# A change to a kernel

A Trainium2 kernel in raw Bass. Each change is traced through the code before it is run; then its result is given, and at the end why.

## The inputs

From the reference program:

~~~python
D_MODEL = 1024
BATCH = 1
SEQ = 512
DEPTH = 1
CHUNK = 64
DN_HEADS = 8
DN_HEAD_DIM = 128
DN_WIDTH = DN_HEADS * DN_HEAD_DIM
CONV_WIDTH = 4
AT_HEADS = 8
AT_HEAD_DIM = 64
AT_WIDTH = AT_HEADS * AT_HEAD_DIM
LEFT_CHUNKS = 8
BAND = LEFT_CHUNKS + 1
REL_CLIP = 256
N_EXPERTS = 64
TOP_K = 6
EXPERT_DIM = 256
SHARED_DIM = 256
ROUTED_SCALE = 2.5
MOE_BLOCK = 128
ALPHA = (2 * DEPTH) ** 0.25
BETA_INIT = (8 * DEPTH) ** -0.25
LN_EPS = 1e-5
RMS_EPS = 1e-6
L2_EPS = 1e-6
NEG_INF = -1e30
_IN_SPLITS = (DN_WIDTH, DN_WIDTH, DN_WIDTH, DN_WIDTH, DN_HEADS, DN_HEADS,
              AT_WIDTH, AT_WIDTH, AT_WIDTH, D_MODEL, D_MODEL)
IN_COLS = sum(_IN_SPLITS)
SPLIT_POINTS = tuple(int(v) for v in np.cumsum(_IN_SPLITS)[:-1])
kernel_name = "hybrid_deltanet_chunkattn_moe_deepnorm"
_drawn_inputs = setup_inputs
def setup_inputs(seed: int = 0) -> dict:
    key = jax.random.key(seed)
    ks = jax.random.split(key, 24)
    L, D = DEPTH, D_MODEL
    nrm = jax.random.normal
    dt = jnp.exp(jax.random.uniform(ks[4], (L, DN_HEADS)) * (math.log(0.1) - math.log(0.001))
                 + math.log(0.001))
    return {
        'x': nrm(ks[0], (BATCH, SEQ, D), jnp.float32),
        'w_in': nrm(ks[1], (L, D, IN_COLS), jnp.float32) * D ** -0.5,
        'conv_w': nrm(ks[2], (L, CONV_WIDTH, 3 * DN_WIDTH), jnp.float32) * CONV_WIDTH ** -0.5,
        'a_log': jnp.log(jax.random.uniform(ks[3], (L, DN_HEADS), jnp.float32, 1.0, 16.0)),
        'dt_bias': dt + jnp.log(-jnp.expm1(-dt)),
        'dn_norm_w': 1.0 + 0.02 * nrm(ks[5], (L, DN_HEAD_DIM), jnp.float32),
        'rel_table': 0.5 * nrm(ks[6], (L, AT_HEADS, 2 * REL_CLIP + 1), jnp.float32),
        'w_branch_a': nrm(ks[7], (L, DN_WIDTH, D), jnp.float32) * DN_WIDTH ** -0.5,
        'w_branch_b': nrm(ks[8], (L, AT_WIDTH, D), jnp.float32) * AT_WIDTH ** -0.5,
        'w_out': nrm(ks[9], (L, D, D), jnp.float32) * D ** -0.5 * BETA_INIT,
        'ln1_g': 1.0 + 0.02 * nrm(ks[10], (L, D), jnp.float32),
        'ln1_b': 0.02 * nrm(ks[11], (L, D), jnp.float32),
        'router_w': nrm(ks[12], (L, D, N_EXPERTS), jnp.float32) * D ** -0.5,
        'router_bias': 0.01 * nrm(ks[13], (L, N_EXPERTS), jnp.float32),
        'expert_w_gate_up': nrm(ks[14], (L, N_EXPERTS, D, 2 * EXPERT_DIM), jnp.float32) * D ** -0.5,
        'expert_w_down': nrm(ks[15], (L, N_EXPERTS, EXPERT_DIM, D), jnp.float32)
                         * EXPERT_DIM ** -0.5 * BETA_INIT,
        'shared_w_gate_up': nrm(ks[16], (L, D, 2 * SHARED_DIM), jnp.float32) * D ** -0.5,
        'shared_w_down': nrm(ks[17], (L, SHARED_DIM, D), jnp.float32) * SHARED_DIM ** -0.5 * BETA_INIT,
        'ln2_g': 1.0 + 0.02 * nrm(ks[18], (L, D), jnp.float32),
        'ln2_b': 0.02 * nrm(ks[19], (L, D), jnp.float32),
    }
def setup_inputs(seed=0):
    import zlib
    import numpy as np
    out = dict(_drawn_inputs(seed))
    spreads = {}
    factors = {'dn_norm_w': 2.776, 'ln2_g': 2.908, 'ln2_b': 2.842}
    for name, (base, spread) in spreads.items():
        noise = np.random.default_rng([zlib.crc32(name.encode()), seed]).standard_normal(out[name].shape)
        drawn = base * np.exp(spread * noise) if base else spread * noise
        out[name] = __import__('jax').numpy.asarray(drawn.astype(out[name].dtype))
    for name, factor in factors.items():
        out[name] = (out[name] * factor).astype(out[name].dtype)
    return out
~~~

## The kernel

This version passes the check below. Parts that the changes do not touch are left out, as marked.

~~~python
import itertools
from contextlib import ExitStack
import concourse.bass as bass
from concourse import mybir
F32 = mybir.dt.float32
F32R = mybir.dt.float32r
BF16 = mybir.dt.bfloat16
I32 = mybir.dt.int32
ALU = mybir.AluOpType
ACT = mybir.ActivationFunctionType
AX = mybir.AxisListType
P = 128
D = 1024
SEQ = 512
KC = D // P
TT = SEQ // P
HEADS = 8
CONV = 4
LEVELS = 7
# ... lines 20 to 25 left out
NE = 64
TOPK = 6
ED = 256
BLK = 64
NBLK = SEQ // BLK
MAXOVER = SEQ * TOPK // BLK
GROUP = 4
# ... lines 33 to 54 left out
class Memory:
    def __init__(self, nc, ctx):
        self.nc, self.ctx, self.allocated = nc, ctx, []
    def sb(self, name, shape, dt=F32):
        return self.ctx.enter_context(self.nc.sbuf_tensor(name, shape, dt))
    def sem(self, name):
        self.allocated.append(self.nc.alloc_semaphore(name))
        return self.allocated[-1]
# ... lines 63 to 66 left out
        mem = Memory(nc, ctx)
# ... lines 68 to 70 left out
def setup_phase(nc, mem, T, ps, x, w_in, conv_w, a_log, dt_bias, dn_norm_w):
# ... lines 72 to 88 left out
    ident, upper, ones = T["ident"], T["upper"], T["ones"]
    xs, xT, GT = T["x"], T["xT"], T["GT"]
# ... lines 91 to 96 left out
    with nc.Block() as block:
        @block.sync
        def _(sp):
            for t in range(TT):
                sp.dma_start(xs[:, t, :], x[0, t * P:(t + 1) * P, :]).then_inc(x_in[t], 16)
# ... lines 102 to 105 left out
        def _(pool):
            steps = 0
            nc.gpsimd.memset(ones[:, :], 1.0).then_inc(pool_step, 1)
            nc.gpsimd.memset(ident[:, :], 0.0).then_inc(pool_step, 1)
# ... lines 110 to 114 left out
            nc.gpsimd.affine_select(out=ident[:, :], in_=ident[:, :], compare_op=ALU.not_equal, fill=1.0,
                                    base=0, pattern=[[-1, P]], channel_multiplier=1).then_inc(const_ready, 1)
            nc.gpsimd.affine_select(out=upper[:, :], in_=ones[:, :], compare_op=ALU.is_ge, fill=0.0,
                                    base=0, pattern=[[1, P]], channel_multiplier=-1).then_inc(const_ready, 1)
            for l in range(LEVELS):
                b = 1 << l
                half = masks[:, l, :].rearrange("p (m r) -> p m r", r=2 * b)[:, :, b:2 * b]
                pool.wait_ge(pool_step, steps)
                nc.gpsimd.memset(half, 1.0).then_inc(pool_step, 1)
                pool.wait_ge(pool_step, steps + 1)
                nc.gpsimd.affine_select(out=half, in_=half, compare_op=ALU.is_ge, fill=0.0, base=0,
                                        pattern=[[-2 * b, P // (2 * b)], [0, b]],
                                        channel_multiplier=1).then_inc(pool_step, 1)
                pool.wait_ge(pool_step, steps + 2)
                nc.gpsimd.affine_select(out=half, in_=half, compare_op=ALU.is_ge, fill=0.0, base=b - 1,
                                        pattern=[[2 * b, P // (2 * b)], [0, b]],
                                        channel_multiplier=-1).then_inc(pool_step, 1)
                steps += 3
        @block.tensor
        def _(pe):
# ... lines 135 to 160 left out
            nc.tensor.transpose(ps[7][:, 0:96], cw_rows[:, :], ident[0:96, 0:96]).then_inc(cw_psum, 1)
# ... lines 162 to 173 left out
            nc.tensor.transpose(ps[7][0:HEADS * TT, 0:P], gw[:, 0, :], ident[:, :]).then_inc(gc_psum, 1)
# ... lines 175 to 202 left out
        def _(dve):
# ... lines 204 to 216 left out
            nc.vector.tensor_tensor(v(1), a_in, row(0), ALU.add).then_inc(gates_dve, 1)
# ... lines 218 to 221 left out
            nc.vector.tensor_scalar(gw[:, 3, :], gw[:, 3, :], 1.0, None, ALU.add).then_inc(gates_dve, 1)
            dve.wait_ge(gates_act, 4)
            nc.vector.scalar_tensor_tensor(out=gw[:, 2, :], in0=gw[:, 1, :], scalar=0.0, in1=gw[:, 5, :],
                                           op0=ALU.max, op1=ALU.add).then_inc(gates_dve, 1)
# ... lines 226 to 228 left out
            nc.vector.tensor_scalar(gw[:, 0, :], gw[:, 0, :], 1.0, None, ALU.add).then_inc(gates_dve, 1)
# ... lines 230 to 240 left out
            nc.vector.tensor_tensor(gw[:, 1, :], gw[:, 5, :], gw[:, 0, :], ALU.subtract).then_inc(gates_dve, 1)
            dve.wait_ge(gc_psum, 1)
            nc.vector.tensor_copy(T["gcT"][:, :], ps[7][0:HEADS * TT, 0:P]).then_inc(gc_ready, 1)
def delta_phase(nc, mem, T, ps, w_in, rel_table, rel_scratch, gc_rows, sums):
    S = mem.sem
# ... lines 246 to 267 left out
    y_ready = mem.sems("y_ready", LEVELS)
    z_psum = mem.sems("z_psum", LEVELS - 1)
# ... lines 270 to 288 left out
    ident, upper, masks = T["ident"], T["upper"], T["masks"]
# ... lines 290 to 322 left out
    on = mem.sb("on", [P, TT, P])
# ... lines 324 to 340 left out
    with nc.Block() as block:
# ... lines 342 to 387 left out
        def _(pe):
# ... lines 389 to 423 left out
            def body(h, fillers):
# ... lines 425 to 464 left out
                block_products(ps[6], lambda part, n: XT[part, n, :], lambda part, n: ident[part, part]).then_inc(x_psum, 1)
                fill(1)
                for l in range(1, LEVELS - 1):
# ... lines 468 to 475 left out
                    pe.wait_ge(y_ready[l], now)
# ... lines 477 to 480 left out
                    block_products(ps[2], lambda part, n: XT[part, n, :], lambda part, n: Y[part, n, :]).then_inc(z_psum[l], 1)
# ... lines 482 to 491 left out
                pe.wait_ge(y_ready[LEVELS - 1], now)
# ... lines 493 to 535 left out
        def _(pool):
            for part in halves:
                nc.gpsimd.tensor_copy(unit[part, :], ident[part, part]).then_inc(blocks_ready, 1)
# ... lines 539 to 560 left out
        def _(act):
# ... lines 562 to 582 left out
            def body(h, last):
# ... lines 584 to 600 left out
                for l in range(1, LEVELS - 1):
                    act.wait_ge(y_psum[l], now)
                    nc.scalar.copy(Y[:, :, :], packed(ps[7])).then_inc(y_ready[l], 1)
# ... lines 604 to 608 left out
                nc.scalar.copy(Y[halves[1], :, :], packed(ps[7], halves[1])).then_inc(y_ready[LEVELS - 1], 1)
# ... lines 610 to 638 left out
        def _(dve):
            def tap(g, k, head1, first=False):
# ... lines 641 to 648 left out
                else:
                    nc.vector.scalar_tensor_tensor(out=ch[:, g, k:SEQ], in0=bank[:, 0:SEQ - k], scalar=w,
                                                   in1=ch[:, g, k:SEQ], op0=ALU.mult, op1=ALU.add).then_inc(tap_done[g][k], 1)
# ... lines 652 to 673 left out
            def body(h, last):
# ... lines 675 to 683 left out
                nc.vector.tensor_scalar(co[:, 0, :], ssq[:, TT:2 * TT], L2_EPS, None, ALU.add).then_inc(coef[0], 1)
# ... lines 685 to 702 left out
                nc.vector.tensor_tensor(XT[:, :, :], all_packed(unit[:, :]), LO[:, 0, :, :], ALU.subtract).then_inc(xt_ready[0], 1)
# ... lines 704 to 713 left out
                nc.vector.tensor_scalar(qterm[:, :], ssq[:, 0:TT], RMS_EPS * P * P, RMS_EPS * P * P * L2_EPS,
                                        ALU.mult, ALU.add).then_inc(qterm_ready, 1)
                for l in range(1, LEVELS - 1):
                    dve.wait_ge(z_psum[l], now)
                    dve.wait_ge(x_ready[l - 1], now)
                    nc.vector.tensor_tensor(X[:, :, :], X[:, :, :], packed(ps[2]), ALU.subtract).then_inc(x_ready[l], 1)
                    dve.wait_ge(zt_psum[l], now)
                    dve.wait_ge(xt_ready[l - 1], now)
                    if l < LEVELS - 2:
                        nc.vector.tensor_tensor(XT[:, :, :], XT[:, :, :], packed(ps[3]), ALU.subtract).then_inc(xt_ready[l], 1)
                    else:
                        nc.vector.tensor_tensor(XF[halves[0], :, 0:HB], XT[halves[0], :, :], packed(ps[3], halves[0]),
                                                ALU.subtract)
                        nc.vector.tensor_tensor(XF[halves[1], :, HB:P], XT[halves[1], :, :], packed(ps[3], halves[1]),
                                                ALU.subtract).then_inc(xt_ready[l], 1)
# ... lines 729 to 738 left out
                for n in range(TT):
                    if n < TT - 1:
# ... lines 741 to 743 left out
                        else:
                            dve.wait_ge(s_ready[n - 1], now)
                            nc.vector.scalar_tensor_tensor(out=St[:, n % 2, :], in0=St[:, (n - 1) % 2, :],
                                                           scalar=hc[:, 4, n:n + 1], in1=ps[6][:, 0:P],
                                                           op0=ALU.mult, op1=ALU.add).then_inc(s_ready[n], 1)
# ... lines 749 to 753 left out
                nc.vector.tensor_tensor(osq[:, 1, :], osq[:, 0, :], qterm[:, :], ALU.add).then_inc(osum_ready, 1)
# ... lines 755 to 763 left out
def attention_phase(nc, mem, T, ps, w_in, w_a):
    S = mem.sem
# ... lines 766 to 780 left out
    ident, xT, aoT = T["ident"], T["xT"], T["aoT"]
# ... lines 782 to 795 left out
    with nc.Block() as block:
# ... lines 797 to 896 left out
        def _(act):
# ... lines 898 to 909 left out
            def weights(j, kt):
                for e in range(2):
# ... lines 912 to 915 left out
                    nc.scalar.copy(PT[:, kt % 2, e, kt * P:SEQ], ps[4 + e][:, kt * P:SEQ]).then_inc(pt_ready[e], 1)
# ... lines 917 to 940 left out
        def _(dve):
            def biased(j, n):
                L = (n + 1) * P
                count = TT * j + turn_of(n) + 1
                for e in range(2):
# ... lines 946 to 948 left out
                    nc.vector.tensor_tensor(rows_of(j, e, n), ps[2 + e][:, 0:L], bias[:, 2 * j + e, 0:L][:, ::-1],
                                            ALU.add).then_inc(sc_ready[e], 1)
# ... lines 951 to 975 left out
def mix_phase(nc, mem, T, ps, w_in, w_a, w_b, w_out, ln_g, ln_b, x1_rows, router_w, router_bias, ws_gu):
    at = T["at"]
# ... lines 978 to 983 left out
    st_done, ag_done, ln_ln, ln_rs, ln_m, ln_done = T["ln_sems"]
# ... lines 985 to 994 left out
    xs, xT, dnT, aoT, ident, upper, eps = (T[n] for n in ("x", "xT", "dnT", "aoT", "ident", "upper", "eps"))
    w_t, aoh, aol = T["w_t"], T["aoh"], T["aol"]
# ... lines 997 to 1001 left out
    g_row, b_row = (aoT[:, 2 * k:2 * k + 2, :].rearrange("p a n -> p (a n)") for k in range(2))
# ... lines 1003 to 1011 left out
    stats, mv, brow, top, topi, topf, place, tok, wk, wsum = (at(n, s, "end", o, dt) for n, s, o, dt in (
# ... lines 1013 to 1023 left out
    HALF = D // 2
    TURNS = KC // 2
    ROUND = 1.5 * 2.0 ** 23
    EACH = TOPK // PARTS
# ... lines 1028 to 1035 left out
    def sync(sp):
# ... lines 1037 to 1060 left out
        sp.dma_start(g_row, ln_g.partition_broadcast(P)).then_inc(ln_in, 16)
# ... lines 1062 to 1064 left out
        sp.wait_ge(prod, tile_of(TURNS - 1, 1, 1))
        load_out(wo_low, 0)
        T["load_gu"](sp, 2, 2)
        sp.wait_ge(prod, tile_of(TURNS - 1, 1, 2))
        T["load_gu"](sp, 0, 0)
        T["load_gu"](sp, 1, 1)
        sp.wait_ge(prod, tile_of(TURNS - 1, 1, 3))
# ... lines 1072 to 1079 left out
    def tensor(pe):
# ... lines 1081 to 1130 left out
        pe.wait_ge(merged, 2 * TURNS)
# ... lines 1132 to 1176 left out
    def scalar(act):
        def high(i, p, k, first=False):
# ... lines 1179 to 1182 left out
        def permute(t):
# ... lines 1184 to 1186 left out
            nc.scalar.copy(x_cols[t % 2].rearrange("p (c q) -> p c q", c=KC),
                           xs[:, t, :].rearrange("p (q c) -> p c q", c=KC)).then_inc(permuted, 1)
        def copy_x1(t, half):
            act.wait_ge(x1t_psum, 2 * t + half + 1)
            nc.scalar.copy(xT[:, half * KC // 2:(half + 1) * KC // 2, tile(t)],
                           ps[2 * t + half][:, :].rearrange("p (c n) -> p c n", n=P)).then_inc(x1t_ready, 1)
        def body(i, first=False, last=False):
# ... lines 1194 to 1205 left out
        body(0, first=True)
# ... lines 1207 to 1209 left out
        act.wait_ge(merged, 2 * TURNS)
        for t in range(TT):
            nc.scalar.preload_act_table_set(LN_EXP)
            act.wait_ge(ag_done, t + 1)
            nc.scalar.activation(mv[:, t, 2:3], mv[:, t, 1:2], ACT.Ln, bias=eps[:, 2:3]).then_inc(ln_ln, 1)
            act.wait_ge(ln_ln, t + 1)
            nc.scalar.activation(mv[:, t, 3:4], mv[:, t, 2:3], ACT.Exp, scale=-0.5).then_inc(ln_rs, 1)
# ... lines 1217 to 1222 left out
            nc.scalar.activation(score[:, t, :], ps[2 * t][:, 0:NE], ACT.Sigmoid).then_inc(sc_done, 1)
# ... lines 1224 to 1231 left out
    def gpsimd(pool):
        nc.gpsimd.tensor_copy(aoh[:, :, :].bitcast(F32R), aoT[:, :, :]).then_inc(aoh_ready, 1)
        pool.wait_ge(aoh_ready, 1)
        nc.gpsimd.tensor_tensor(aol[:, :, :].bitcast(F32R), aoT[:, :, :], aoh[:, :, :], ALU.subtract).then_inc(ao_split, 1)
        nc.gpsimd.iota(iota_e[:, :], pattern=[[1, P]], base=0, channel_multiplier=0,
                       allow_small_or_imprecise_dtypes=True).then_inc(gs, 1)
        nc.gpsimd.iota(tok[:, :], pattern=[[P, TT]], base=-int(OOB), channel_multiplier=1,
                       allow_small_or_imprecise_dtypes=True).then_inc(gs, 1)
        for h in range(4):
            of_h = spread[:, 16 * h:16 * h + 16].rearrange("p (l r) -> p l r", r=4)
            for r0, r1, first in ((h, 4, 0), (0, h, 16 * (4 - h))):
                if r0 < r1:
                    nc.gpsimd.iota(of_h[:, :, r0:r1], pattern=[[1, 4], [16, r1 - r0]], base=4 * h + first,
                                   channel_multiplier=0, allow_small_or_imprecise_dtypes=True).then_inc(gs, 1)
        nc.gpsimd.tensor_tensor(strict[:, :], upper[:, :], ident[:, :], ALU.subtract).then_inc(gs, 1)
# ... lines 1247 to 1249 left out
    def vector(dve):
# ... lines 1251 to 1255 left out
        def low(i, p, k, first=False):
# ... lines 1257 to 1259 left out
            nc.vector.tensor_tensor(w_lo[:, k % 2, 0:n, :].bitcast(F32R), full,
                                    w_hi[:, k % 2, 0:n, :], ALU.subtract).then_inc(lo_ready, 1)
        def body(i, last=False):
            for p in range(2):
# ... lines 1264 to 1272 left out
                nc.vector.tensor_tensor(mT[:, 2 * i + p, :], sg[:, p, 0, :], sg[:, p, 1, :], ALU.add).then_inc(merged, 1)
        def normalise(t):
            dve.wait_ge(mix_psum, t + 1)
            for half in range(2):
                of = slice(half * HALF, (half + 1) * HALF)
                nc.vector.scalar_tensor_tensor(out=xs[:, t, of], in0=xs[:, t, of], scalar=ALPHA, in1=ps[2 * t + half][:, :],
                                               op0=ALU.mult, op1=ALU.add).then_inc(z_done, 1)
            for half in range(2):
                dve.wait_ge(z_done, 2 * t + half + 1)
                nc.vector.bn_stats(stats[:, t, half, :], xs[:, t, half * HALF:(half + 1) * HALF]).then_inc(st_done, 1)
            dve.wait_ge(st_done, 2 * t + 2)
            nc.vector.bn_aggr(mv[:, t, 0:2], stats[:, t, :, :]).then_inc(ag_done, 1)
# ... lines 1285 to 1287 left out
            nc.vector.scalar_tensor_tensor(out=xs[:, t, :], in0=xs[:, t, :], scalar=mv[:, t, 0:1], in1=g_row,
                                           op0=ALU.subtract, op1=ALU.mult).then_inc(ln_m, 1)
            dve.wait_ge(ln_m, t + 1)
            dve.wait_ge(ln_rs, t + 1)
            nc.vector.scalar_tensor_tensor(out=xs[:, t, :], in0=xs[:, t, :], scalar=mv[:, t, 3:4], in1=b_row,
                                           op0=ALU.mult, op1=ALU.add).then_inc(ln_done, 1)
        def choose(t):
# ... lines 1295 to 1302 left out
            with nc.allow_low_precision(reason="zeros and ones"):
                nc.vector.tensor_reduce(M[:, t, :], hot[:, :, t, :].rearrange("p k e -> p e k"), AX.X,
                                        ALU.add).then_inc(m_ready if t == TT - 1 else rt, 1)
# ... lines 1306 to 1345 left out
        then(nc.vector.scalar_tensor_tensor(out=count[:, 2, :], in0=count[:, 2, :], scalar=float(NE), in1=iota_e[:, 0:NE],
                                            op0=ALU.add, op1=ALU.subtract))
        then(nc.vector.tensor_scalar(count[:, 2, :], count[:, 2, :], float(BLK), -float(BLK), ALU.mult, ALU.add))
        then(nc.vector.scalar_tensor_tensor(out=where[:, :, :], in0=pos, scalar=float(BLK),
                                            in1=count[:, 2:3, :].broadcast_to([P, TT, NE]), op0=ALU.is_ge, op1=ALU.mult))
# ... lines 1351 to 1354 left out
        then(nc.vector.scalar_tensor_tensor(out=at_k[:, 1, :, :], in0=chosen, scalar=float(BLK), in1=at_k[:, 0, :, :],
                                            op0=ALU.mult, op1=ALU.add))
        then(nc.vector.tensor_scalar(at_k[:, 2, :, :], at_k[:, 1, :, :], 31.5, 1.0 / BLK, ALU.subtract, ALU.mult))
        then(nc.vector.tensor_scalar(at_k[:, 2, :, :], at_k[:, 2, :, :], ROUND, ROUND, ALU.add, ALU.subtract))
        then(nc.vector.scalar_tensor_tensor(out=at_k[:, 3, :, :], in0=at_k[:, 2, :, :], scalar=-float(BLK),
                                            in1=at_k[:, 1, :, :], op0=ALU.mult, op1=ALU.add))
        dve.wait_ge(x1_out[0], 32)
        for part in range(PARTS):
            ks = slice(part * EACH, (part + 1) * EACH)
            of = [P, EACH, TT, BLK]
            nc.vector.tensor_tensor(in_list[:, ks, :, :],
                                    iota_e[:, :].unsqueeze(1).unsqueeze(1).broadcast_to([P, EACH, TT, P]),
                                    at_k[:, 2, ks, :].unsqueeze(3).broadcast_to([P, EACH, TT, P]), ALU.is_equal)
            then(nc.vector.tensor_tensor(work[:, ks, :, :], spread[:, :].unsqueeze(1).unsqueeze(1).broadcast_to(of),
                                         at_k[:, 3, ks, :].unsqueeze(3).broadcast_to(of), ALU.is_equal))
            nc.vector.tensor_tensor(held[:, ks, :, 0, :], work[:, ks, :, :],
                                    tok[:, :].unsqueeze(1).unsqueeze(3).broadcast_to(of), ALU.mult)
            nc.vector.tensor_tensor(held[:, ks, :, 1, :], work[:, ks, :, :],
                                    wk[:, ks, :].unsqueeze(3).broadcast_to(of), ALU.mult).then_inc(lists_ready, 1)
        nc.vector.memset(T["over_from"][:, 0:1], 0)
        nc.vector.tensor_copy(T["over_from"][:, 1:NE + 1], count[0:1, 1, :])
# ... lines 1376 to 1379 left out
        for a in range(2):
            part = slice(a * BLK, (a + 1) * BLK)
            mm = nc.vector.tensor_scalar(T["tok_idx"][part, :], ps[4][part, bass.ds(a, NE // 2, 2)], OOB, None, ALU.add)
        mm.then_inc(idx_ready, 1)
        nc.vector.tensor_scalar(T["tok_over"][:, :], ps[4][:, NE:LISTS], OOB, None, ALU.add).then_inc(idx_ready, 1)
        nc.vector.tensor_scalar(T["row_idx"][:, :], ps[4][:, 0:LISTS], 2.0, place[:, 0:1], ALU.mult, ALU.add).then_inc(idx_ready, 1)
# ... lines 1386 to 1390 left out
def experts_phase(nc, mem, T, ps, x1_rows, sums, w_down, ln_g, ln_b, out):
    STEPS = 2 * GROUP
    PAIRS = STEPS // 2
    TURNS = NE // STEPS
    SHARED_TURN = TURNS // 2
    gu_in, dn_in = T["gu_in"], T["dn_in"]
    at = T["at"]
# ... lines 1398 to 1400 left out
    xt_psum = mem.sems("ext_psum", STEPS)
    xt_ready = mem.sems("ext_ready", STEPS)
    gu_psum = mem.sems("gu_psum", GROUP)
    gate_ready = mem.sem("gate_ready")
    h_ready = mem.sems("h_ready", GROUP)
    h_psum = mem.sems("h_psum", GROUP)
    ht_ready = mem.sems("ht_ready", GROUP)
    y_psum = mem.sems("ey_psum", GROUP)
    y_ready = mem.sems("ey_ready", GROUP)
    col2_ready = mem.sems("col2_ready", GROUP)
    scattered = mem.sems("scattered", GROUP)
# ... lines 1412 to 1415 left out
    over_gu_psum, over_gate, over_h = mem.sem("over_gu_psum"), mem.sem("over_gate"), mem.sem("over_h")
    over_h_psum, over_ht, over_y_psum = mem.sem("over_h_psum"), mem.sem("over_ht"), mem.sem("over_y_psum")
    over_y, over_col2 = mem.sem("over_y"), mem.sem("over_col2")
    sd_psum, sd_done = mem.sem("sd_psum"), mem.sem("sd_done")
# ... lines 1420 to 1426 stand in the diff
    list_psum, idx_ready, first_col, sg_act = T["list_psum"], T["idx_ready"], mem.sem("first_col"), T["sg_act"]
    ident, wgu, wdn = T["ident"], T["wgu"], T["wdn"]
    tok_idx, tok_over, row_idx, slot_w, over_from = (T[n] for n in ("tok_idx", "tok_over", "row_idx", "slot_w", "over_from"))
    xg, col = T["xg"], T["col"]
# ... lines 1431 to 1433 left out
    y = at("expert_y", [P, GROUP, D // 2], "aoT")
    xgT = at("gathered_xT", [P, 2, KC, P], "av")
    gate_o, h_o, hT_o = (at(n, [P, P], "qkT", 512 * k) for k, n in enumerate(("over_gate", "over_hidden", "over_hiddenT")))
    col2, col_o, col2_o = (at(n, [P, w], "qkT", 1536 + 32 * k, I32) for k, (n, w) in enumerate(
        (("row_col", GROUP), ("over_tok_col", 1), ("over_row_col", 1))))
    ws_down = at("ws_down", [P, ED // P, D], "bias")
    xo = at("over_x", [BLK, D], "bias", 8192)
    parts = [slice(0, BLK), slice(BLK, P)]
    HALF = D // 2
    xs, eps = T["x"], T["eps"]
    shared = ps[5]
    even_sums = xg
# ... lines 1446 to 1451 stand in the diff
    def block_at(i, s):
        return s % GROUP, i * (STEPS // GROUP) + (s // GROUP + 1)
    def later_blocks(engine, i, s):
        return tuple(engine.value_load(over_from[0:1, bass.ds(STEPS * i + (s + k), 1)], min_val=0, max_val=MAXOVER)
                     for k in range(2))
    def sync(sp):
        with sp.Fori(1, NE // GROUP) as i:
            for s in range(GROUP + 1):
                if s < GROUP:
                    T["load_gu"](sp, s, GROUP * i + s, lambda: sp.wait_ge(h_psum[s], i))
                if s:
                    T["load_down"](sp, s - 1, GROUP * i + (s - 1), lambda: sp.wait_ge(y_psum[s - 1], i))
        for a in range(2):
# ... lines 1465 to 1475 stand in the diff
            sp.wait_ge(ln_done, TT + t + 1)
            sp.dma_start(out[0, t * P:(t + 1) * P, :], xs[:, t, :]).then_inc(out_done, 16)
        sp.wait_ge(out_done, 16 * TT)
    def gpsimd(pool):
        last_token, last_row = pool.to_reg(SEQ - 1), pool.to_reg(SUMS - 1)
        def gather(i, q):
            for a in range(2):
                pool.wait_ge(xt_psum[2 * q + a], i)
            nc.gpsimd.tensor_copy(col[:, q:q + 1], tok_idx[:, bass.ds(PAIRS * i + q, 1)]).then_inc(col_ready[q], 1)
            pool.wait_ge(blank, 1)
            pool.wait_ge(col_ready[q], i)
            nc.gpsimd.indirect_dma_start(
# ... lines 1488 to 1507 stand in the diff
                compute_op=ALU.add).then_inc(scattered[k], 16)
        def gather_later(j, now, first=False):
            copied = first_over_col if first else over_col
            nc.gpsimd.tensor_copy(col_o[:, :], tok_over[:, bass.ds(j, 1)]).then_inc(copied, 1)
# ... lines 1512 to 1517 left out
        def later(i, s, alone):
            start, end = later_blocks(pool, i, s)
            with pool.If(start < end):
                with pool.Fori(start, end) as j:
                    pool.wait_ge(over_xt_psum, j + 2)
                    gather_later(j + 2, j + 2)
                    if not alone:
                        before, then_ = block_at(i, s - 3)
                        pool.wait_ge(scattered[before], 16 * then_)
                    pool.wait_ge(over_y, j + 2)
                    nc.gpsimd.tensor_copy(col2_o[:, :], row_idx[:, bass.ds(j + NE, 1)]).then_inc(over_col2, 1)
                    pool.wait_ge(blank, 1)
                    pool.wait_ge(over_col2, j + 2)
                    nc.gpsimd.indirect_dma_start(
                        out=sums[(s + 1) % 2][:, :], out_offset=bass.IndirectOffsetOnAxis(ap=col2_o[:, :], axis=0),
                        in_=yo[:, :], in_offset=None, bounds_check=last_row, oob_is_err=False,
                        compute_op=ALU.add).then_inc(over_free, 16)
                    pool.wait_ge(over_free, 16 * j + 32)
        def turn(i, first=False, last=False):
            for s in range(STEPS):
# ... lines 1538 to 1544 stand in the diff
                out=xg[:, q, :], out_offset=None, in_=x1_rows[:, :],
                in_offset=bass.IndirectOffsetOnAxis(ap=col[:, q:q + 1], axis=0),
                bounds_check=last_token, oob_is_err=False).then_inc(gathered[q], 16)
        pool.wait_ge(list_psum, 1)
        nc.gpsimd.memset(xo[:, :], 0.0).then_inc(blank, 1)
# ... lines 1550 to 1559 left out
        pool.dma_start(yo[:, :], x1_rows[0:P, 0:D // 2]).then_inc(over_free, 16)
        nc.gpsimd.memset(blank_word[:, 1:2], 0.0).then_inc(over_y, 1)
        nc.gpsimd.memset(blank_word[:, 2:3], 0.0).then_inc(over_col2, 1)
        pool.wait_ge(over_xt_psum, 1)
        gather_later(1, 1)
# ... lines 1565 to 1580 stand in the diff
            if not first:
                before, then_ = (q - 1) % PAIRS, i + (q - 1) // PAIRS + 1
                pe.wait_ge(xt_ready[2 * before + a], then_)
            for c in range(KC // 2):
                chunk = a * KC // 2 + c
                mm = nc.tensor.transpose(ps[2 + a][:, c * P:(c + 1) * P], xg[:, q, chunk * P:(chunk + 1) * P], ident[:, :])
            mm.then_inc(xt_psum[2 * q + a], 1)
        def gate_up_products(bank, x, k, part):
            for c in range(KC):
                halves = wgu[k][:, c, :].rearrange("p (g n a) -> p a g n", g=2, a=2)
                for a in range(2):
                    mm = nc.tensor.matmul(bank[parts[a], 0:2 * P], x[:, c, part], halves[:, a, :, :],
                                          start=(c == 0), stop=(c == KC - 1))
            return mm
        def down_products(bank, hidden_t, k):
            for c in range(2):
                for a in range(2):
                    mm = nc.tensor.matmul(bank[parts[a], :], hidden_t[:, c * BLK:(c + 1) * BLK],
                                          wdn[k][:, c, a * (D // 2):(a + 1) * (D // 2)], start=(c == 0), stop=(c == 1))
            return mm
        def over_transposes(bank):
            nc.tensor.matmul(bank[:, 0:BLK], xo[:, 0:P], ident[0:BLK, 0:BLK], start=True, stop=True)
            for c in range(1, KC):
                mm = nc.tensor.transpose(bank[:, c * BLK:(c + 1) * BLK], xo[:, c * P:(c + 1) * P], ident[0:BLK, 0:BLK])
            mm.then_inc(over_xt_psum, 1)
        def later(i, s, last=False):
            k, now = block_at(i, s)
            a = (s + 1) % 2
            q = (s - 1) // 2 if last and s == STEPS - 1 else (s + 1) // 2
            start, end = later_blocks(pe, i, s)
            with pe.If(start < end):
                with pe.Fori(start, end) as j:
                    pe.wait_ge(over_y, j + 1)
                    pe.wait_ge(over_xt_ready, j + 1)
                    gate_up_products(shared, xoT, k, slice(0, BLK)).then_inc(over_gu_psum, 1)
# ... lines 1616 to 1619 left out
                    nc.tensor.transpose(shared[:, 0:P], h_o[:, :], ident[:, :]).then_inc(over_h_psum, 1)
# ... lines 1621 to 1624 left out
        def gate_up(i, s, first=False):
            k, now = block_at(i, s)
# ... lines 1627 to 1630 left out
            if not first:
                before, then_ = block_at(i, s - 2)
                pe.wait_ge(h_ready[before], then_)
            gate_up_products(ps[k % 2], xgT[:, s // 2 % 2, :, :], k, parts[s % 2]).then_inc(gu_psum[k], 1)
        def hidden(i, s, first=False):
            k, now = block_at(i, s)
            pe.wait_ge(h_ready[k], now)
            nc.tensor.transpose(ps[4][:, k % 2 * P:k % 2 * P + P], h[:, k % 2, :], ident[:, :]).then_inc(h_psum[k], 1)
        def down(i, s, first=False):
            k, now = block_at(i, s)
            pe.wait_ge(dn_in[k], 16 * now)
            pe.wait_ge(ht_ready[k], now)
            if not first:
                before, then_ = block_at(i, s - 2)
                pe.wait_ge(y_ready[before], then_)
            down_products(ps[6 + k % 2], hT[:, k % 2, :], k).then_inc(y_psum[k], 1)
        def shared_down(i, t):
            if t == 0:
                pe.wait_ge(ws_in, 16)
            before, then_ = block_at(i, t - 2)
            pe.wait_ge(y_ready[before], then_)
            for half in range(2):
                if half:
                    pe.wait_ge(sd_done, 2 * t + 1)
                for k in range(2):
                    mm = nc.tensor.matmul(ps[6 + t % 2][:, :], T["shared_hT"][:, k, t * P:(t + 1) * P],
                                          ws_down[:, k, half * HALF:(half + 1) * HALF],
                                          start=(k == 0), stop=(k == 1))
                mm.then_inc(sd_psum, 1)
        def turn(i, first=False, last=False, shared_too=False):
            for s in range(STEPS):
                gate_up(i, s, first and s < 2)
                if not (last and s >= STEPS - 2):
# ... lines 1664 to 1668 left out
                later(i, s, last)
                if shared_too and 0 < s <= TT:
                    pe.wait_ge(sd_done, 2 * s)
# ... lines 1672 to 1679 left out
        turn(0, first=True)
        with pe.Fori(1, SHARED_TURN) as i:
            turn(i)
        turn(SHARED_TURN, shared_too=True)
        with pe.Fori(SHARED_TURN + 1, TURNS - 1) as i:
# ... lines 1685 to 1690 stand in the diff
            with act.If(start < end):
                with act.Fori(start, end) as j:
                    act.wait_ge(over_gu_psum, j + 1)
                    nc.scalar.activation(gate_o[:, :], shared[:, 0:P], ACT.Silu).then_inc(over_gate, 1)
# ... lines 1695 to 1699 left out
        def turn(i, first=False):
            for s in range(STEPS):
                k, now = block_at(i, s)
                act.wait_ge(gu_psum[k], now)
                nc.scalar.activation(gate[:, k % 2, :], ps[k % 2][:, 0:P], ACT.Silu).then_inc(gate_ready, 1)
                if first and s == 0:
                    act.dma_start(ws_down[:, :, :], w_down.rearrange("(c p) n -> p c n", p=P)).then_inc(ws_in, 16)
                    act.dma_start(g_row[:, :], ln_g.partition_broadcast(P)).then_inc(ln_in, 16)
                    act.dma_start(b_row[:, :], ln_b.partition_broadcast(P)).then_inc(ln_in, 16)
                later(i, s)
                if not (first and s == 0):
                    b, then_ = block_at(i, s - 1)
                    act.wait_ge(y_psum[b], then_)
                    if not (first and s <= GROUP):
                        act.wait_ge(scattered[b], 16 * (then_ - 1))
                    nc.scalar.copy(y[:, b, :], ps[6 + b % 2][:, :]).then_inc(y_ready[b], 1)
                act.wait_ge(h_psum[k], now)
                nc.scalar.copy(hT[:, k % 2, :], ps[4][:, k % 2 * P:k % 2 * P + P]).then_inc(ht_ready[k], 1)
        turn(0, first=True)
        with act.Fori(1, TURNS) as i:
            turn(i)
        b, then_ = block_at(TURNS - 1, STEPS - 1)
        act.wait_ge(y_psum[b], then_)
        act.wait_ge(scattered[b], 16 * (then_ - 1))
        nc.scalar.copy(y[:, b, :], ps[6 + b % 2][:, :]).then_inc(y_ready[b], 1)
        nc.scalar.preload_act_table_set(LN_EXP)
        for t in range(TT):
            act.wait_ge(ag_done, TT + t + 1)
            nc.scalar.activation(mv[:, t, 2:3], mv[:, t, 1:2], ACT.Ln, bias=eps[:, 2:3]).then_inc(ln_ln, 1)
            act.wait_ge(ln_ln, TT + t + 1)
            nc.scalar.activation(mv[:, t, 3:4], mv[:, t, 2:3], ACT.Exp, scale=-0.5).then_inc(ln_rs, 1)
    def vector(dve):
# ... lines 1732 to 1740 left out
        def later(i, s):
            start, end = later_blocks(dve, i, s)
            with dve.If(start < end):
                with dve.Fori(start, end) as j:
                    dve.wait_ge(over_gate, j + 1)
                    weighted(h_o[:, :], gate_o[:, :], shared[:, P:2 * P], j + NE).then_inc(over_h, 1)
                    dve.wait_ge(over_xt_psum, j + 2)
                    copy_over_x(ps[2 + (s + 1) % 2])
        def turn(i, first=False, last=False, shared_too=False):
            for s in range(STEPS):
# ... lines 1751 to 1756 stand in the diff
                if first and s == 0:
                    dve.wait_ge(over_xt_psum, 1)
                    copy_over_x(shared)
                later(i, s)
                if shared_too and s < TT:
                    for half in range(2):
                        at = slice(half * HALF, (half + 1) * HALF)
                        dve.wait_ge(sd_psum, 2 * s + half + 1)
                        nc.vector.scalar_tensor_tensor(out=xs[:, s, at], in0=xs[:, s, at], scalar=ALPHA,
                                                       in1=ps[6 + s % 2][:, :], op0=ALU.mult,
                                                       op1=ALU.add).then_inc(sd_done, 1)
        for a in range(2):
            copy_x(0, 0, a)
        turn(0, first=True)
        with dve.Fori(1, SHARED_TURN) as i:
            turn(i)
        turn(SHARED_TURN, shared_too=True)
        with dve.Fori(SHARED_TURN + 1, TURNS - 1) as i:
            turn(i)
# ... lines 1776 to 1792 stand in the diff
                                           op0=ALU.mult, op1=ALU.add).then_inc(ln_done, 1)
    return sync, tensor, scalar, gpsimd, vector
def mix_and_experts_phase(nc, mem, T, ps, mix_args, experts_args):
    mix, experts = mix_phase(nc, mem, T, ps, *mix_args), experts_phase(nc, mem, T, ps, *experts_args)
# ... lines 1797 to 1817 left out
def program(nc, x, w_in, conv_w, a_log, dt_bias, dn_norm_w, rel_table, w_branch_a, w_branch_b, w_out, ln1_g, ln1_b,
            router_w, router_bias, expert_w_gate_up, expert_w_down, shared_w_gate_up, shared_w_down, ln2_g, ln2_b,
            out):
    with ExitStack() as ctx:
        mem = Memory(nc, ctx)
        ps = [ctx.enter_context(nc.psum_tensor(f"bank{i}", [P, 512], F32)) for i in range(8)]
        T = {
            "ident": mem.sb("ident", [P, P]),
# ... lines 1826 to 1829 left out
            "xT": mem.sb("xT", [P, KC, SEQ]),
# ... lines 1831 to 1847 left out
        T["dnT"] = front.sb("dnT", [P, HEADS, SEQ])
        region_aoT = nc.sbuf_base
        T["aoT"] = front.sb("aoT", [P, AHEADS // 2, SEQ])
        w_in, conv_w, rel_table = w_in[0], conv_w[0], rel_table[0]
        rel_scratch = nc.dram_tensor("rel_scratch", [AHEADS, SEQ + P], F32, kind="Internal").ap()
        gc_rows = nc.dram_tensor("gc_rows", [HEADS * TT, P], F32, kind="Internal").ap()
        x1_rows = nc.dram_tensor("x1_rows", [SEQ, D], F32, kind="Internal").ap()
# ... lines 1855 to 1872 left out
        parts = ctx.enter_context(ExitStack())
# ... lines 1874 to 1882 left out
        T["w_t"] = split.sb("w_tile", [P, 4 * KC, P])
        T["w_hi"], T["w_lo"] = split.sb("w_hi", [P, 2, KC, P]), split.sb("w_lo", [P, 2, KC, P])
        T["aoh"], T["aol"] = split.sb("aoh", [P, AW // P, SEQ]), split.sb("aol", [P, AW // P, SEQ])
        def at(name, shape, where, offset=0, dt=F32):
            return nc.alloc_sbuf_tensor_at(name, shape, dt, offset=region[where] + offset)
        T["at"] = at
        for n, before in zip(("w_hi", "w_lo", "aoh", "aol", "end"), ("w_t", "w_hi", "w_lo", "aoh", "aol")):
# ... lines 1890 to 1901 left out
        T["gu_in"], T["dn_in"] = mem.sems("gu_in", GROUP), mem.sems("dn_in", GROUP)
        T["gathered"] = mem.sems("gathered", GROUP)
        def load_gu(sp, s, e, free=None):
# ... lines 1905 to 1910 left out
        def load_down(sp, s, e, free=None):
# ... lines 1912 to 1919 left out
        T["ln_sems"] = [mem.sem(n) for n in ("st_done", "ag_done", "ln_ln", "ln_rs", "ln_m", "ln_done")]
# ... lines 1921 to 1946 left out
~~~

## The check

Each version is built for the chip and then run in the instruction-level simulator with its race detector on. The run must end, and the outputs must be finite and agree with the reference within bounds. A version can fail by a data race, a semaphore race, a deadlock, NaN or inf, wrong values, a read of memory that it has not written, or a refusal by the build. The simulator fills memory that was never written with NaN and refuses most reads of bytes that still belong to an earlier tile.

## Change 1, to the kernel above

~~~diff
--- before.py
+++ after.py
@@ -1420,7 +1420,8 @@
     over_free = mem.sem("over_free")
     over_added = mem.sem("over_added")
     sums_in = [mem.sems(f"sums_in{n}_", TT) for n in range(2)]
-    even_added, odd_added = mem.sem("even_added"), mem.sem("odd_added")
+    even_added, z_psum = mem.sem("even_added"), mem.sem("z_psum")
+    rows_ready, hot_ready = mem.sem("rows_ready"), mem.sem("hot_ready")
     ln_in = mem.sem("fln_in")
     st_done, ag_done, ln_ln, ln_rs, ln_m, ln_done = T["ln_sems"]
     out_done = mem.sem("out_done")
@@ -1446,6 +1447,11 @@
     odd_sums = T["xT"][:, :, :].rearrange("p (t a) n -> p t (a n)", t=TT)
     blank_word = at("blank_word", [P, 3], "qkT", 1632)
     g_row, b_row = at("ln2_g_row", [P, D], "w_t"), at("ln2_b_row", [P, D], "w_t", 4096)
+    DIRECT = 2
+    row_of = at("row_of", [P, SEQ], "w_t", 8192)
+    hot_row = at("hot_row", [P, DIRECT, SEQ], "w_t", 8192 + 4 * SEQ)
+    hot_at = at("hot_at", [P, DIRECT], "w_t", 8192 + 4 * SEQ * (DIRECT + 1))
+    z_banks = [(ps[2], ps[3]), (ps[0], ps[1]), (ps[4], ps[6]), (ps[2], ps[3])]
     stats = at("ln2_stats", [P, TT, 2, 6], "qkT", 1664)
     mv = at("ln2_mv", [P, TT, 4], "qkT", 1856)
     token_rows = [a.rearrange("(t p a) c -> t p (a c)", t=TT, p=P) for a in sums]
@@ -1465,11 +1471,11 @@
             sp.wait_ge(xt_psum[STEPS - 2 + a], TURNS)
         sp.wait_ge(over_added, 1)
         for k in (0, 2):
-            sp.wait_ge(scattered[k], 16 * NE // GROUP)
+            sp.wait_ge(scattered[k], 16 * (NE // GROUP - k // 2))
         for t in range(TT):
             sp.dma_start(even_sums[:, t, :], token_rows[0][t, :, :]).then_inc(sums_in[0][t], 16)
         for k in (1, 3):
-            sp.wait_ge(scattered[k], 16 * NE // GROUP)
+            sp.wait_ge(scattered[k], 16 * (NE // GROUP - k // 2))
         for t in range(TT):
             sp.dma_start(odd_sums[:, t, :], token_rows[1][t, :, :]).then_inc(sums_in[1][t], 16)
         for t in range(TT):
@@ -1488,20 +1494,15 @@
                 out=xg[:, q, :], out_offset=None, in_=x1_rows[:, :],
                 in_offset=bass.IndirectOffsetOnAxis(ap=col[:, q:q + 1], axis=0),
                 bounds_check=last_token, oob_is_err=False).then_inc(gathered[q], 16)
-        def scatter(i, s, alone=False, last=False):
+        def scatter(i, s, alone=False):
             k, now = block_at(i, s)
-            if last:
-                pool.wait_ge(scattered[k], 16 * (now - 1))
-            else:
-                pool.wait_ge(y_ready[k], now)
+            pool.wait_ge(y_ready[k], now)
             if not alone:
                 before, then_ = block_at(i, s - 2)
                 pool.wait_ge(scattered[before], 16 * then_)
             nc.gpsimd.tensor_copy(col2[:, k:k + 1], row_idx[:, bass.ds(STEPS * i + s, 1)]).then_inc(col2_ready[k], 1)
             pool.wait_ge(blank, 1)
             pool.wait_ge(col2_ready[k], now)
-            if last:
-                pool.wait_ge(y_ready[k], now)
             nc.gpsimd.indirect_dma_start(
                 out=sums[s % 2][:, :], out_offset=bass.IndirectOffsetOnAxis(ap=col2[:, k:k + 1], axis=0),
                 in_=y[:, k, :], in_offset=None, bounds_check=last_row, oob_is_err=False,
@@ -1538,7 +1539,7 @@
                 if s % 2 == 0 and not last:
                     gather(i + 1, s // 2)
                 later(i, s, first and s < 3)
-                if not (first and s == 0):
+                if not (first and s == 0) and not (last and s > STEPS - DIRECT):
                     scatter(i, s - 1, first and s < 3)
         def first_gather(q):
             nc.gpsimd.indirect_dma_start(
@@ -1565,16 +1566,15 @@
         turn(0, first=True)
         with pool.Fori(1, TURNS - 1) as i:
             turn(i)
+        for a in range(2):
+            nc.gpsimd.iota(row_of[parts[a], :], pattern=[[2, SEQ]], base=a, channel_multiplier=0,
+                           allow_small_or_imprecise_dtypes=True).then_inc(rows_ready, 1)
+            pool.wait_ge(rows_ready, a + 1)
         turn(TURNS - 1, last=True)
         nc.gpsimd.memset(blank_word[:, 0:1], 0.0).then_inc(over_added, 1)
-        scatter(TURNS - 1, STEPS - 1, last=True)
         blocks = pool.value_load(over_from[0:1, NE:NE + 1], min_val=0, max_val=MAXOVER)
         pool.wait_ge(over_free, 16 * blocks + 16)
         pool.wait_ge(over_gathered, 16 * blocks + 32)
-        pool.wait_ge(sd_done, 2 * TT)
-        for t in range(TT):
-            pool.wait_ge(sums_in[0][t], 16)
-            nc.gpsimd.tensor_tensor(xs[:, t, :], xs[:, t, :], even_sums[:, t, :], ALU.add).then_inc(even_added, 1)
     def tensor(pe):
         def transposes(i, q, a, first=False):
             pe.wait_ge(gathered[q], 16 * i + 16)
@@ -1685,6 +1685,30 @@
             turn(i)
         turn(TURNS - 1, last=True)
         down(TURNS - 1, STEPS - 1)
+        def direct(t, n):
+            k, now = block_at(TURNS - 1, STEPS - DIRECT + n)
+            pe.wait_ge(y_ready[k], now)
+            for a in range(2):
+                nc.tensor.matmul(z_banks[t][a][:, :], hot_row[parts[a], n, t * P:(t + 1) * P], y[parts[a], k, :],
+                                 start=(n == 0), stop=False)
+        def sums_and_rest(t):
+            pe.wait_ge(sums_in[1][t], 16)
+            for a in range(2):
+                nc.tensor.matmul(z_banks[t][a][:, :], ident[:, :], odd_sums[:, t, a * HALF:(a + 1) * HALF], start=False, stop=False)
+            pe.wait_ge(even_added, t + 1)
+            for a in range(2):
+                mm = nc.tensor.matmul(z_banks[t][a][:, :], ident[:, :], xs[:, t, a * HALF:(a + 1) * HALF], start=False, stop=True)
+            mm.then_inc(z_psum, 1)
+        pe.wait_ge(hot_ready, 1)
+        for n in range(DIRECT):
+            for t in range(TT - 1):
+                direct(t, n)
+        for t in range(TT):
+            if t == TT - 1:
+                pe.wait_ge(ln_m, TT + 1)
+                for n in range(DIRECT):
+                    direct(t, n)
+            sums_and_rest(t)
     def scalar(act):
         def later(i, s):
             start, end = later_blocks(act, i, s)
@@ -1751,6 +1775,13 @@
                 k, now = block_at(i, s)
                 dve.wait_ge(gate_ready, STEPS * i + (s + 1))
                 weighted(h[:, k % 2, :], gate[:, k % 2, :], ps[k % 2][:, P:2 * P], STEPS * i + s).then_inc(h_ready[k], 1)
+                if last and s == 2:
+                    dve.wait_ge(rows_ready, 2)
+                    nc.vector.tensor_copy(hot_at[:, :], row_idx[:, NE - DIRECT:NE]).then_inc(rows_ready, 1)
+                    dve.wait_ge(rows_ready, 3)
+                    for n in range(DIRECT):
+                        mm = nc.vector.tensor_scalar(hot_row[:, n, :], row_of[:, :], hot_at[:, n:n + 1], None, ALU.is_equal)
+                    mm.then_inc(hot_ready, 1)
                 if not (last and s >= STEPS - 2):
                     q = s // 2 + 1
                     copy_x(i + q // PAIRS, q % PAIRS, s % 2)
@@ -1776,17 +1807,20 @@
         turn(TURNS - 1, last=True)
         dve.wait_ge(ln_in, 32)
         for t in range(TT):
-            dve.wait_ge(sums_in[1][t], 16)
-            dve.wait_ge(even_added, t + 1)
-            nc.vector.tensor_tensor(xs[:, t, :], xs[:, t, :], odd_sums[:, t, :], ALU.add).then_inc(odd_added, 1)
-            dve.wait_ge(odd_added, t + 1)
+            dve.wait_ge(sums_in[0][t], 16)
+            nc.vector.tensor_tensor(xs[:, t, :], xs[:, t, :], even_sums[:, t, :], ALU.add).then_inc(even_added, 1)
+        for t in range(TT):
+            dve.wait_ge(z_psum, t + 1)
             for half in range(2):
-                nc.vector.bn_stats(stats[:, t, half, :], xs[:, t, half * HALF:(half + 1) * HALF]).then_inc(st_done, 1)
+                nc.vector.bn_stats(stats[:, t, half, :], z_banks[t][half][:, :]).then_inc(st_done, 1)
             dve.wait_ge(st_done, 2 * (TT + t) + 2)
             nc.vector.bn_aggr(mv[:, t, 0:2], stats[:, t, :, :]).then_inc(ag_done, 1)
             dve.wait_ge(ag_done, TT + t + 1)
-            nc.vector.scalar_tensor_tensor(out=xs[:, t, :], in0=xs[:, t, :], scalar=mv[:, t, 0:1], in1=g_row[:, :],
-                                           op0=ALU.subtract, op1=ALU.mult).then_inc(ln_m, 1)
+            for half in range(2):
+                of = slice(half * HALF, (half + 1) * HALF)
+                mm = nc.vector.scalar_tensor_tensor(out=xs[:, t, of], in0=z_banks[t][half][:, :], scalar=mv[:, t, 0:1],
+                                                    in1=g_row[:, of], op0=ALU.subtract, op1=ALU.mult)
+            mm.then_inc(ln_m, 1)
             dve.wait_ge(ln_m, TT + t + 1)
             dve.wait_ge(ln_rs, TT + t + 1)
             nc.vector.scalar_tensor_tensor(out=xs[:, t, :], in0=xs[:, t, :], scalar=mv[:, t, 3:4], in1=b_row[:, :],
~~~

### Trace

1. The diff, hunk by hunk.
- 1420: `odd_added` goes; `z_psum`, `rows_ready`, `hot_ready` come.
- 1446: `row_of`, `hot_row`, `hot_at` in region "w_t" from byte 8192; `z_banks` = (2,3), (0,1), (4,6), (2,3).
- 1465: SP waits `scattered[k]` at 16·(16 − k//2).
- 1488, 1538, 1565: Pool drops the last two scatters and the even add; two iotas fill `row_of`.
- 1685: TensorE adds `direct` and `sums_and_rest` into `z_banks`.
- 1751: VectorE builds `hot_at`, `hot_row` at last turn, s = 2.
- 1776: VectorE does the even add; statistics and first LayerNorm op read `z_banks`.

2. Scatter counts. STEPS = 8, TURNS = 8, `now` = 2i + s//4 + 1. In turn 7, `s > 6` skips only s = 7, so blocks −1..5 are scattered; block 6 and the deleted block-7 call vanish. `scattered[0]`, `[1]` end at 16·16 = 256, `[2]`, `[3]` at 16·15 = 240. SP waits 256, 240, 256, 240: matching. ScalarE's waits `16 * (then_ - 1)` for blocks 6 and 7 are 240, which is reached. Pool's `later(7,7)` waits block 4, `scattered[0]` ≥ 256, also reached. The direct experts are 62 and 63, equal to `row_idx[:, NE - DIRECT:NE]`.

3. New SBUF names. `w_t` holds 32·128·4 = 16384 bytes. `hot_at` starts at 8192 + 6144 = 14336 and ends at 14344, inside it and above `b_row` (4096..8191). `row_of` is written on both partition halves, values 2·token + a; with `row_idx` = 2·token + `place`, the one-hot picks row p's token, provided `place` is the half index (definition left out). `rows_ready` runs 1, 2 (Pool waits after each), then 3 after `dve.wait_ge(rows_ready, 2)`: each count has one source. `hot_at` is fp32, `row_idx` is converted by the copy. The second `tensor_scalar` carries `hot_ready`; VectorE's queue is strict FIFO. TensorE reads after `pe.wait_ge(hot_ready, 1)`.

4. Waits lost with Pool's block. `sd_done` was VectorE's own writes to `xs` in turn 4; the even add is now on VectorE, which since then waited on TensorE results issued after `pe.wait_ge(sd_done, 2 * s)`. `even_sums` is guarded by `sums_in[0][t]`, `xs` for TensorE by `even_added`, `odd_sums` by `sums_in[1][t]`. Does VectorE's write of `xs[:, t]` race TensorE's read of it? `dve.wait_ge(z_psum, t + 1)` stands before it, and matmuls complete in program order.

5. Earlier users of the z banks, before `direct(t, 0)`, which waits `hot_ready` and `y_ready[2]` ≥ 16 (ScalarE's copy of block 6, at s = 7).
- Banks 2, 3: last regular reader is `copy_x` at s ≤ 5 on VectorE. TensorE's `hidden(7,7)` waits `h_ready[3]` ≥ 16, issued later on VectorE; closed by that wait. `copy_over_x(ps[2 + (s+1) % 2])` in `later(7,7)` reads bank 2; the TensorE waits after `over_xt_psum` are in left-out lines 1621 to 1624.
- Banks 0, 1: readers are Silu and `weighted` of blocks 6, 7. `weighted` follows `gate_ready`, and `h_ready` was waited in `hidden`. Ordered.
- Bank 4: last reader is the `hT` copy of block 7; `down(7,7)` waits `ht_ready[3]` ≥ 16 before the directs.
- Bank 6: last reader is the y copy of block 6, which is exactly `y_ready[2]` ≥ 16. Bank 7, still being copied, is not in `z_banks`.

6. Reuse of banks 2, 3 by t = 3. `ln_m` is 4 after the mix phase; `pe.wait_ge(ln_m, TT + 1)` = 5 is the increment on the second of t = 0's two subtract-multiply ops, after `bn_stats` and `ag_done`. All t = 0 readers precede it. No cycle: VectorE's t = 0 needs `z_psum` ≥ 1, issued earlier, and the even adds need only DMAs.

7. Row tiles in `direct`. For a = 0 both operands start at partition 0 with K = 64; for a = 1 at partition 64. These are different row tiles, each writing all 128 partitions of a whole bank. The Trainium skill, "PSUM — Partial Sum Buffer", states that different row tiles may not access one bank together without software synchronisation. Does any bank get both? `z_banks[t][a]` gives each a its own bank: banks 2, 0, 4 from rows 0..63, banks 3, 1, 6 from rows 64..127, for n = 0 and n = 1 alike. No direct pair shares a bank across tiles.

8. Do half-row and full-row matmuls meet in one bank unsynchronised? `sums_and_rest` writes the same bank with K = 128. For t = 3 the issue order is bank 2 (rows 0..63), 3 (64..127), 2, 3, then `pe.wait_ge(sums_in[1][3], 16)`, then bank 2 and 3 at full rows. That wait is on a DMA, not on TensorE. Likewise `down(7,7)` writes bank 7 only, while the earlier full-row transpose into bank 4 is ordered by `ht_ready`. A full-row matmul uses every row group, so it overlaps the half tile's rows; the Trainium skill, "TensorE: Matmul & The Clock Gate", says weight loads overlap running matmuls across differing row groups or into the background buffer, and matmuls start and end in program order. The measured collision concerns row tiles of one tiling mode. These are two modes sharing rows; the skill does not say that such a pair collides. The order rests on program order alone, the weakest point so far.

9. Accumulation bits. `start=(n == 0)` clears each bank once over all four quadrants (M = 128, N = 512, one bank); three later matmuls add. No other start lands in these banks in between. t = 3 restarts 2 and 3. `bn_stats` reads 512 fp32 from PSUM; the `scalar_tensor_tensor` has one PSUM tensor input, which is legal.

10. Values. `y[parts[a], k, :]` is fully written by ScalarE's copy from a bank that `down_products` filled on both halves. Empty slots get an out-of-range `row_idx`, so a zero one-hot; 0·y is NaN only if y is non-finite. Empty rows come from `xg` rows skipped by the gather, holding earlier finite values, and the slot weight; `weighted` is left out. The identity matmuls are fp32 pass-throughs, as at `over_transposes`; z = direct + odd sums + (α·x + shared + even sums), the former total. Overflow of experts 62, 63 still goes to `sums` and is covered by `over_added`, after `later`'s `over_free` wait.

11. Weighing. Counts match, every bank handover has a named wait, and no instruction breaks a stated rule. Remaining possibilities: a flagged conflict between half-row and full-row matmuls in one bank (step 8), and the overflow copy from bank 2. The riskiest new access with a printed closer is t = 3's rewrite of banks 2 and 3, closed by `pe.wait_ge(ln_m, TT + 1)`. A pass is the likeliest outcome, with a race second.

Verdict before the run: it passes the check (chance of passing: 66 in 100).

### Result

The version passed the check. It also gave the right result on a Trainium2 chip.

## Why change 1 passed

A near version failed with a data race:

~~~text
RaceCondition: Serialization hazard (Pool instruction with Q7 core 0 writing SBUF partitions 64-79 then Pool instruction with Q7 core 4 writing SBUF partitions 64-79): the earlier instruction is Pool instruction #332 and engine Pool is only synchronized with Pool instructions through #329 when the current instruction issues; two Q7 cores both reading, or both writing, the same 16 SBUF partitions at the same time can corrupt data and hang the Pool engine (seen on trn2 hardware). Make the Pool engine wait for the earlier instruction's completion before it issues the current one.
Earlier instruction:
[cut]
~~~

From that version to this one:

~~~diff
--- before.py
+++ after.py
@@ -1570,4 +1570,5 @@
             nc.gpsimd.iota(row_of[parts[a], :], pattern=[[2, SEQ]], base=a, channel_multiplier=0,
                            allow_small_or_imprecise_dtypes=True).then_inc(rows_ready, 1)
+            pool.wait_ge(rows_ready, a + 1)
         turn(TURNS - 1, last=True)
         nc.gpsimd.memset(blank_word[:, 0:1], 0.0).then_inc(over_added, 1)
~~~

The most fragile place is the pair of iotas that fill `row_of` on Pool. The one for a = 1 starts at partition 64. In the near version, without `pool.wait_ge(rows_ready, a + 1)`, the run stopped on a serialization hazard: instruction #332 has Q7 core 0 writing partitions 64-79, and a later Pool instruction has core 4 writing the same partitions, with Pool synchronized only through #329.

The message does not name the lines. Likely #332 is the a = 1 iota, and the later one a full-partition Pool write after it, such as `nc.gpsimd.tensor_copy(col2[:, k:k + 1], ...)` in `scatter`.

The deciding rule comes from the message: two Q7 cores must not write the same 16 partitions at once, whatever the bytes. The Trainium skill, "GPSIMD Engine Reference", says consecutive Pool instructions are no barrier between cores.

The added wait, at 1 and then 2, holds Pool until each iota completes, before `turn(TURNS - 1, last=True)` issues anything. This version gave the right result on the chip; no chip run of the near version is shown.

The trace in hindsight. Step 3 is false in one point: `tok` is filled from base `-int(OOB)` and `tok_idx` adds `OOB` back to `ps[4]`, so `ps[4]` holds token − OOB and `row_idx` is 2·(token − OOB) + `place`; `place` must carry 2·OOB besides the half index, which is also what makes the empty slots of step 10 out of range. The closing line was noted in step 3, "Pool waits after each", but only as semaphore counting. The Q7 same-partition hazard was never raised, and step 11 named a different access, the rewrite of banks 2 and 3, as riskiest. Steps 2, 5 and 6 carried the forecast.

Steps 3 (`place`), 5 (overflow waits) and 10 (`weighted`) rested on left-out lines; step 8 rested on program order. The simulator flagged neither the half-row and full-row matmuls sharing a bank nor the overflow copy from bank 2, and the chip run gave right values. That settles both doubts only for the inputs and paths that were run.

To carry over. When a change adds Pool instructions on a partition range that starts at 64, check that Pool waits for each one's completion before the next Pool instruction in which other Q7 cores write those partitions, even into another tensor.
